# A change to a kernel

A Trainium2 kernel in Tile for eight cores. Each change is traced through the code before it is run; then its result is given, and at the end why.

## The inputs

From the reference program:

~~~python
D_MODEL = 1024
BATCH = 1
SEQ = 256
DEPTH = 2
GRID_W = 64
CTX_LEN = 256
EPS = 1e-6
ROPE_THETA = 10000.0
ROT_DIM = 32
Q_BLOCK = 128
DA_HEADS = 6
DA_DIM = ROT_DIM
DA_VDIM = 2 * DA_DIM
DA_W = DA_HEADS * DA_VDIM
MLA_HEADS = 6
MLA_Q_RANK = 256
MLA_KV_RANK = 128
MLA_NOPE = 64
MLA_ROPE = ROT_DIM
MLA_VDIM = 64
MLA_W = MLA_HEADS * MLA_VDIM
HG_HEADS = 4
HG_KDIM = 128
HG_VDIM = 64
HG_CHUNK = 64
HG_KW = HG_HEADS * HG_KDIM
HG_VW = HG_HEADS * HG_VDIM
FORGET_FLOOR = 1e-30
D_MIX = DA_W + MLA_W + HG_VW
D_IN = 3 * DA_W + MLA_Q_RANK + MLA_KV_RANK + MLA_ROPE + 3 * HG_KW + 2 * HG_VW
D_FF = 4 * D_MODEL
N_MOD = 6
kernel_name = 'hybrid_parallel_group_dit_block'
_drawn_inputs = setup_float32
def setup_float32(seed: int = 0) -> dict:
    key = jax.random.key(0)
    ks = jax.random.split(key, 24)
    f32 = jnp.float32
    def nrm(k, shape, scale):
        return jax.random.normal(k, shape, f32) * scale
    return {
        'x': nrm(ks[0], (BATCH, SEQ, D_MODEL), 1.0),
        'c': nrm(ks[1], (BATCH, D_MODEL), 1.0),
        'ctx': nrm(ks[2], (BATCH, CTX_LEN, D_MODEL), 1.0),
        'c_ctx': nrm(ks[3], (D_MODEL,), 1.0),
        'w_mod': nrm(ks[4], (DEPTH, D_MODEL, N_MOD * D_MODEL), 0.5 * D_MODEL ** -0.5),
        'b_mod': nrm(ks[5], (DEPTH, N_MOD * D_MODEL), 0.01),
        'g_mix': 1.0 + nrm(ks[6], (DEPTH, D_MODEL), 0.05),
        'g_mlp': 1.0 + nrm(ks[7], (DEPTH, D_MODEL), 0.05),
        'w_in': nrm(ks[8], (DEPTH, D_MODEL, D_IN), D_MODEL ** -0.5),
        'w_out': nrm(ks[9], (DEPTH, D_MIX, D_MODEL), D_MIX ** -0.5),
        'da_lambda': nrm(ks[10], (DEPTH, 4, DA_DIM), 0.1),
        'da_subln_g': 1.0 + nrm(ks[11], (DEPTH, DA_VDIM), 0.05),
        'mla_g_cq': 1.0 + nrm(ks[12], (DEPTH, MLA_Q_RANK), 0.05),
        'mla_g_ckv': 1.0 + nrm(ks[13], (DEPTH, MLA_KV_RANK), 0.05),
        'mla_w_uq': nrm(ks[14], (DEPTH, MLA_Q_RANK, MLA_HEADS * (MLA_NOPE + MLA_ROPE)), MLA_Q_RANK ** -0.5),
        'mla_w_ukv': nrm(ks[15], (DEPTH, MLA_KV_RANK, MLA_HEADS * (MLA_NOPE + MLA_VDIM)), MLA_KV_RANK ** -0.5),
        'hg_lower_bounds': 1.0 + nrm(ks[16], (2, DEPTH, HG_KW), 0.1),
        'hg_norm_g': 1.0 + nrm(ks[17], (DEPTH, HG_VDIM), 0.05),
        'w_ff1': nrm(ks[18], (DEPTH, D_MODEL, D_FF), D_MODEL ** -0.5),
        'w_ff2': nrm(ks[19], (DEPTH, D_FF, D_MODEL), D_FF ** -0.5),
        'g_final': 1.0 + nrm(ks[20], (D_MODEL,), 0.05),
    }
def setup_float32(seed=0):
    import zlib
    import numpy as np
    out = dict(_drawn_inputs(seed))
    spreads = {}
    factors = {'g_mix': 3.174,
     'da_lambda': 5.566,
     'da_subln_g': 5.664,
     'mla_g_cq': 8.0,
     'mla_g_ckv': 8.0,
     'hg_lower_bounds': 8.0,
     'hg_norm_g': 8.0}
    for name, (base, spread) in spreads.items():
        noise = np.random.default_rng([zlib.crc32(name.encode()), seed]).standard_normal(out[name].shape)
        drawn = base * np.exp(spread * noise) if base else spread * noise
        out[name] = jnp.asarray(drawn.astype(out[name].dtype))
    for name, factor in factors.items():
        out[name] = (out[name] * factor).astype(out[name].dtype)
    return out
def setup_inputs():
    return {k: jnp.asarray(v).astype(jnp.bfloat16) for k, v in setup_float32(0).items()}
~~~

## The kernel

This version passes the check below. Parts that the changes do not touch are left out, as marked.

~~~python
import math
import numpy as np
import ml_dtypes
from concourse import mybir, bass
AF = mybir.ActivationFunctionType
ALU = mybir.AluOpType
AX = mybir.AxisListType
BF = mybir.dt.bfloat16
HF = mybir.dt.float16
F32 = mybir.dt.float32
ALL = ("core_a", "core_b", "hbm")
GROUPS = [list(range(8))]
EPS = 1e-6
T = 32
LNF = math.log(1e-30)
LV = (1, 2, 4, 8, 16, 32, 64)
def input_shard_spec():
    return {
        "w_mod": (None, None, ALL),
        "b_mod": (None, ALL),
        "w_ff1": (None, None, ALL),
        "w_ff2": (None, ALL, None),
    }
def _const_tables():
    cols = {}
    parts = []
    n = 0
    def add(name, a):
        nonlocal n
        cols[name] = (n, n + a.shape[1])
        parts.append(a.astype(np.float32))
        n += a.shape[1]
    add("ident", np.eye(128))
    blk = np.zeros((128, 128))
    blk[:64, :64] = 1
    blk[64:, 64:] = 1
    add("blk64", blk)
    rot32 = np.zeros((32, 32))
    for d in range(32):
        if (d % 16) < 8:
            rot32[d + 8, d] = -1.0
        else:
            rot32[d - 8, d] = 1.0
    for nm, base in (("q", 0), ("k", 64)):
        sel = np.zeros((128, 128))
        rot = np.zeros((128, 128))
        for c in range(2):
            for d in range(32):
                sel[base + 32 * c + d, 64 * c + d] = 1.0
            rot[base + 32 * c: base + 32 * c + 32, 64 * c: 64 * c + 32] = rot32
        add("sel" + nm, sel)
        add("rot" + nm, rot)
    r = np.zeros((128, 32))
    r[:32] = rot32
    add("rot32", r)
    s = np.arange(128)[:, None]
    for B in LV:
        j = np.arange(64)[None, :]
        b, i = j // B, j % B
        same = (s // (2 * B)) == b
        up = (s % (2 * B)) >= B
        add("m%d" % B, (same & ~up).astype(np.float32))
    add("flip", np.eye(128)[::-1])
    return np.concatenate(parts, axis=1).astype(np.float16), cols
def _rope_tables():
    tok = np.arange(256)
    inv = (10000.0 ** (-np.arange(8, dtype=np.float32) / 8)).astype(np.float32)
    row = (tok // 64).astype(np.float32)
    col = (tok % 64).astype(np.float32)
    p = np.arange(128) % 32
    ax, f = p // 16, p % 8
    pos = np.where(ax[:, None] == 0, row[None, :], col[None, :]).astype(np.float32)
    ang = pos * inv[f][:, None]
    return np.concatenate([np.cos(ang), np.sin(ang)], axis=1).astype(np.float32)
def kernel(tc, ins, outs):
    nc = tc.nc
    from contextlib import ExitStack
    es = ExitStack()
    with es:
        W = es.enter_context(tc.sbuf_pool(name="w", bufs=1))
        WK = es.enter_context(tc.sbuf_pool(name="wk", bufs=2))
        PS = es.enter_context(tc.psum_pool(name="ps", bufs=3))
        PSH = es.enter_context(tc.psum_pool(name="psh", bufs=2))
        PSA = es.enter_context(tc.psum_pool(name="psa", bufs=1))
        K(nc, tc, ins, outs, W, WK, PS, PSH, PSA).run()
class K:
    def __init__(self, nc, tc, ins, outs, W, WK, PS, PSH, PSA):
        self.nc, self.tc, self.ins, self.out = nc, tc, ins, outs[0]
        self.W, self.WK, self.PS, self.PSH, self.PSA = W, WK, PS, PSH, PSA
    def mm(self, out, lhsT, rhs, start=False, stop=True):
        self.nc.tensor.matmul(out, lhsT=lhsT, rhs=rhs, start=start, stop=stop, skip_group_check=True)
    def zero(self, ps, n, p0=0, p1=128):
        self.mm(ps, self.zeros[:, 0:p1 - p0], self.zeros[:, 0:n], start=True)
    def ps(self, dt=F32, n=512):
        return self.PS.tile([128, n], dt, name="mm", tag="mm")
    def acc(self, kind):
        return self.PSA.tile([128, 512], F32, name="acc" + kind, tag="acc" + kind)
    def wk(self, shape, dt, name, bufs=None):
        return self.WK.tile(shape, dt, name=name, tag=name, **({"bufs": bufs} if bufs else {}))
    def bcast(self, dst, src, pattern_in, pattern_out, stream=None, kind="repeat"):
        with self.tc.collective(replica_groups=GROUPS, shared_outs=[dst], sems=1, stream=stream) as cc:
            inc = cc.remote_dma_broadcast_einops(dst, src, remote_sem=cc.sems[0], **{kind: pattern_in + " -> " + pattern_out})
            cc.wait_inc(cc.sems[0], inc, acquire=[dst])
    def ld(self, out, src, ax=None, n=1):
        if n == 1:
            return self.nc.sync.dma_start(out=out, in_=src)
        w = out.shape[ax] // n
        for i in range(n):
            c = (slice(None),) * ax + (slice(i * w, (i + 1) * w),)
            self.nc.sync.dma_start(out=out[c], in_=src[c])
    def load_first(self):
        nc, W, ins = self.nc, self.W, self.ins
        self.pid = pid = nc.sync.partition_id()
        tab, self.cc = _const_tables()
        self.cin = W.tile([128, 8, 2], BF, name="cin")
        self.ld(self.cin[:, :, 0], ins["c_ctx"].rearrange("(p k) -> p k", p=128))
        self.ld(self.cin[:, :, 1], ins["c"][0].rearrange("(p k) -> p k", p=128))
        self.wmod, self.bmod, self.wl = [None, None], [None, None], [None, None]
        self.load_mod(0)
        self.xo = W.tile([64, 1024], BF, name="xo")
        self.ld(self.xo[0:32, :], ins["ctx"][0, bass.ds(pid * 32, 32), :])
        self.ld(self.xo[32:64, :], ins["x"][0, bass.ds(pid * 32, 32), :])
        self.ctab = W.tile([128, tab.shape[1]], HF, name="ctab")
        self.ld(self.ctab[:], nc.inline_tensor(tab, name="ctab_d")[:])
        gm = self.gm = W.tile([128, 5, 8], BF, name="gm")
        for l in range(2):
            self.ld(gm[:, l, :], ins["g_mix"][l].rearrange("(k p) -> p k", p=128))
            self.ld(gm[:, 2 + l, :], ins["g_mlp"][l].rearrange("(k p) -> p k", p=128))
        self.ld(gm[:, 4, :], ins["g_final"].rearrange("(k p) -> p k", p=128))
        self.load_layer_a(0)
    def load_mod(self, l):
        v = self.ins["w_mod"][l].rearrange("(p k) c -> p k c", p=128)
        self.wmod[l] = self.WK.tile([128, 8, 768], BF, name=f"wmod{l}", tag="wmod", bufs=1)
        self.ld(self.wmod[l], v, 1, 8)
        self.bmod[l] = self.W.tile([128, 6], BF, name=f"bmod{l}")
        self.ld(self.bmod[l][:], self.ins["b_mod"][l].rearrange("(i p) -> p i", p=128))
    def load_layer_a(self, l):
        nc, W, ins, pid = self.nc, self.W, self.ins, self.pid
        d = self.wl[l] = {}
        v = ins["w_in"][l].rearrange("(k p) c -> p k c", p=128)
        def tl(name, shape, dt=BF):
            d[name] = W.tile(shape, dt, name=f"{name}{l}")
            return d[name]
        wlat = tl("wlat", [128, 8, 416])
        self.ld(wlat, v[:, :, 1152:1568], 1, 8)
        wA = tl("wA", [128, 8, 128])
        self.ld(wA[:, :, 0:64], v[:, :, bass.ds(pid * 64, 64)])
        self.ld(wA[:, :, 64:128], v[:, :, bass.ds(pid * 64 + 384, 64)])
        wV = tl("wV", [128, 8, 128])
        self.ld(wV[:, :, 0:64], v[:, :, bass.ds(pid * 64 + 768, 64)])
        self.ld(wV[:, :, 64:128], v[:, :, bass.ds((pid // 2) * 64 + 3104, 64)])
        wZ = tl("wZ", [128, 8, 128])
        self.ld(wZ[:, :, 0:64], v[:, :, bass.ds(pid * 64 + 2080, 64)])
        self.ld(wZ[:, :, 64:128], v[:, :, bass.ds(pid * 64 + 2592, 64)])
        wQ = tl("wQ", [128, 8, 64])
        self.ld(wQ[:], v[:, :, bass.ds(pid * 64 + 1568, 64)])
        if l == 0:
            rt = nc.inline_tensor(_rope_tables(), name="rope_d")
            self.rope = W.tile([128, 512], F32, name="rope")
            self.ld(self.rope[:], rt[:])
            self.ropeo = W.tile([32, 2, T], F32, name="ropeo")
            self.ld(self.ropeo[:, 0, :], rt[0:32, bass.ds(pid * 32, 32)])
            self.ld(self.ropeo[:, 1, :], rt[0:32, bass.ds(pid * 32 + 256, 32)])
        sv = tl("sv", [128, 8])
        self.ld(sv[:, 0:2], ins["mla_g_cq"][l].rearrange("(k p) -> p k", p=128))
        self.ld(sv[:, 2:3], ins["mla_g_ckv"][l].rearrange("(k p) -> p k", p=128))
        if l:
            for dr in range(2):
                self.ld(sv[64 * dr:64 * dr + 64, 3:5], ins["hg_lower_bounds"][dr, :, bass.ds(pid * 64, 64)].rearrange("y p -> p y"))
        for h in range(2):
            self.ld(sv[64 * h:64 * h + 64, 5:6], ins["da_subln_g"][l].rearrange("(p o) -> p o", o=1))
        self.ld(sv[64:128, 6:7], ins["hg_norm_g"][l].rearrange("(p o) -> p o", o=1))
        wuq = tl("wuq", [128, 2, 576])
        self.ld(wuq[:], ins["mla_w_uq"][l].rearrange("(k p) c -> p k c", p=128))
        wukv = tl("wukv", [128, 768])
        self.ld(wukv[:], ins["mla_w_ukv"][l])
        lamr = tl("lamr", [128, 128])
        self.ld(lamr[:], ins["da_lambda"][l].rearrange("a b -> (a b)").partition_broadcast(128))
        wgate = tl("wgate", [128, 8, 256])
        self.ld(wgate, v[:, :, 3360:3616], 1, 2)
    def load_layer_b(self, l):
        ins = self.ins
        d = self.wl[l]
        wo = d["wo"] = self.WK.tile([128, 8, 1024], BF, name=f"wo{l}", tag="wo", bufs=1)
        src = ins["w_out"][l]
        for i in range(2):
            c = slice(512 * i, 512 * i + 512)
            self.ld(wo[0:64, 0:4, c], src[0:256, c].rearrange("(j p) c -> p j c", p=64), 1, 2)
            self.ld(wo[64:128, 0:4, c], src[768:1024, c].rearrange("(j p) c -> p j c", p=64), 1, 2)
            self.ld(wo[:, 4:8, c], src[256:768, c].rearrange("(j p) c -> p j c", p=128), 1, 4)
        w1 = d["w1"] = self.WK.tile([128, 8, 512], BF, name=f"w1{l}", tag="w1", bufs=1)
        self.ld(w1, ins["w_ff1"][l].rearrange("(k p) c -> p k c", p=128), 1, 8)
        w2 = d["w2"] = self.WK.tile([128, 4, 1024], BF, name=f"w2{l}", tag="w2", bufs=1)
        for i in range(2):
            c = slice(512 * i, 512 * i + 512)
            self.ld(w2[:, :, c], ins["w_ff2"][l].rearrange("(k p) c -> p k c", p=128)[:, :, c], 1, 4)
    def gate_loads(self, src):
        t = self.wk([1, 16], src.dtype, "junk", bufs=4)
        return self.nc.sync.dma_start(out=t[:], in_=src)
    def setup(self):
        nc, W = self.nc, self.W
        nc.scalar.preload_act_table_set("natural_log_exp_and_others")
        self.zeros = W.tile([128, 512], BF, name="zeros")
        nc.vector.memset(self.zeros[:], 0.0)
        self.ones = W.tile([128, 128], BF, name="ones")
        nc.vector.memset(self.ones[:], 1.0)
        self.epsb = W.tile([128, 1], F32, name="epsb")
        nc.vector.memset(self.epsb[:], EPS)
        self.epsy = W.tile([128, 1], F32, name="epsy")
        nc.vector.memset(self.epsy[:], EPS / 4096)
        self.zb = W.tile([128, 1], F32, name="zb")
        nc.vector.memset(self.zb[:], 0.0)
        self.onerow = W.tile([128, 1], F32, name="onerow")
        nc.vector.memset(self.onerow[:], 0.0)
        nc.vector.memset(self.onerow[32:33, :], 64.0)
        nc.vector.memset(self.onerow[96:97, :], 64.0)
        self.load_first()
        self.identb = W.tile([128, 128], BF, name="identb")
        self.ident = self.ctab[:, self.cc["ident"][0]:self.cc["ident"][1]]
        nc.vector.tensor_copy(self.identb[:], self.ident)
        e = self.wk([128, 16], F32, "ce")
        cin = self.cin[:].rearrange("p k g -> p (k g)")
        nc.scalar.activation(e[:], cin, AF.Exp, scale=-1.0)
        nc.vector.tensor_scalar(e[:], e[:], 1.0, None, ALU.add)
        nc.vector.reciprocal(e[:], e[:])
        self.sc = W.tile([128, 8, 2], HF, name="sc")
        nc.vector.tensor_tensor(self.sc[:].rearrange("p k g -> p (k g)"), e[:], cin, ALU.mult)
        self.xT = [W.tile([128, 8, T], F32, name=f"xT{g}") for g in range(2)]
        pt = self.ps(BF, 1024)
        for k in range(8):
            nc.tensor.transpose(pt[:, k * 64:(k + 1) * 64], self.xo[0:64, k * 128:(k + 1) * 128], self.identb[0:64, 0:64])
        for g in range(2):
            nc.vector.tensor_copy(self.xT[g][:], pt[:, 0:512].rearrange("p (k g t) -> p g k t", k=8, g=2)[:, g])
    def tab(self, name):
        a, b = self.cc[name]
        return self.ctab[:, a:b]
    def mods(self, l):
        nc, W = self.nc, self.W
        ps = self.ps()
        for i in range(6):
            for k in range(8):
                self.mm(ps[:, 2 * i:2 * i + 2], self.wmod[l][:, k, i * 128:(i + 1) * 128], self.sc[:, k, :], start=(k == 0))
        own = W.tile([128, 6, 2], F32, name=f"modown{l}")
        nc.vector.tensor_tensor(own[:], ps[:, 0:12].rearrange("p (i g) -> p i g", g=2),
                                self.bmod[l][:].unsqueeze(2).to_broadcast([128, 6, 2]), ALU.add)
        m = W.tile([128, 8, 12], F32, name=f"mod{l}")
        self.bcast(m[:], own[:].rearrange("p i g -> p (i g)"), "R p c", "S p R c", stream="m")
        yield 4.5
        mv = m[:].rearrange("p r c -> p (r c)").rearrange("p (j k g) -> p j k g", j=6, g=2)
        A = W.tile([128, 2, 8, 2], F32, name=f"modA{l}")
        for u, (jj, gi) in enumerate(((1, l), (4, 2 + l))):
            nc.vector.scalar_tensor_tensor(A[:, u], mv[:, jj], 1.0, self.gm[:, gi, :].unsqueeze(2).to_broadcast([128, 8, 2]),
                                           ALU.add, ALU.mult)
        self.mod[l] = mv
        self.modA[l] = A
        yield 0.3
        yield ("set", f"mod{l}")
    def layer_prep(self, l):
        nc, W = self.nc, self.W
        d = self.wl[l]
        li = 0.8 - 0.6 * math.exp(-0.3 * l)
        t = self.wk([128, 2, 32], F32, "lamt")
        lv = d["lamr"][:].rearrange("p (a b c) -> p a b c", a=2, b=2)
        nc.vector.tensor_tensor(t[:], lv[:, :, 0, :], lv[:, :, 1, :], ALU.mult)
        s = self.wk([128, 2], F32, "lams")
        nc.vector.tensor_reduce(s[:], t[:], AX.X, ALU.add)
        nc.scalar.activation(s[:], s[:], AF.Exp)
        nl = d["nlam"] = W.tile([128, 1], F32, name=f"nlam{l}")
        nc.vector.scalar_tensor_tensor(nl[:], s[:, 1:2], -li, s[:, 0:1], ALU.add, ALU.subtract)
        lb = d["lb"] = W.tile([128, 2], F32, name=f"lb{l}")
        if l == 0:
            nc.vector.memset(lb[:, 0:1], 0.0)
        else:
            nc.vector.tensor_tensor(lb[:, 1:2], d["sv"][:, 3:4], d["sv"][:, 4:5], ALU.subtract)
            nc.scalar.activation(lb[:, 1:2], lb[:, 1:2], AF.Exp)
            nc.vector.tensor_scalar(lb[:, 1:2], lb[:, 1:2], 1.0, None, ALU.add)
            nc.vector.reciprocal(lb[:, 0:1], lb[:, 1:2])
        nc.vector.tensor_scalar(lb[:, 1:2], lb[:, 0:1], -1.0, 1.0, ALU.mult, ALU.add)
        gv = d["gv"] = self.W.tile([128, 3], F32, name=f"gv{l}")
        nc.vector.tensor_scalar(gv[:, 0:1], d["sv"][:, 5:6], 1.0 - li, None, ALU.mult)
        nc.vector.tensor_copy(gv[0:64, 1:2], gv[0:64, 0:1])
        nc.vector.tensor_copy(gv[64:128, 1:2], d["sv"][64:128, 6:7])
        gf = d["gf"] = W.tile([128, 3], F32, name=f"gf{l}")
        nc.vector.tensor_copy(gf[:], d["sv"][:, 0:3])
        pt = self.ps(BF, 1024)
        for h in range(6):
            nc.tensor.transpose(pt[0:64, h * 128:(h + 1) * 128], d["wukv"][:, h * 128:h * 128 + 64], self.identb[:])
        wk = d["wukT"] = W.tile([64, 6, 128], BF, name=f"wukT{l}")
        nc.vector.tensor_copy(wk[:].rearrange("p h c -> p (h c)"), pt[0:64, 0:768])
    def norm(self, l, g, u):
        nc = self.nc
        x = self.xT[g]
        A, B = (lambda: self.modA[l][:, u, :, g].unsqueeze(2).to_broadcast([128, 8, T]),
                lambda: self.mod[l][:, 3 * u, :, g].unsqueeze(2).to_broadcast([128, 8, T]))
        early = l == 0 and u == 0
        sq = self.wk([128, 8, T], BF, "nsq")
        nc.scalar.activation(sq[:], x[:], AF.Square)
        xa = self.wk([128, 8, T], F32, "nxa")
        if not early:
            nc.vector.tensor_tensor(xa[:], x[:], A(), ALU.mult)
        yield 0.5
        ps = self.ps()
        for k in range(8):
            self.mm(ps[:, 0:T], self.ones[:], sq[:, k, :], start=(k == 0))
        r = self.rstd(ps[:, 0:T], 1.0 / 1024, [128, T], "nr")
        yield 1.1
        rb = r[:].unsqueeze(1).to_broadcast([128, 8, T])
        nc.vector.tensor_tensor(xa[:], x[:] if early else xa[:], rb, ALU.mult)
        if early:
            yield ("wait", f"mod{l}")
            nc.vector.tensor_tensor(xa[:], xa[:], A(), ALU.mult)
        h = self.W.tile([128, 8, T], BF if u else HF, name=f"h{l}{g}{u}")
        nc.vector.tensor_tensor(h[:], xa[:], B(), ALU.add)
        yield 0.8
        return h
    def recip(self, out, src):
        self.nc.scalar.activation(out, src, AF.Ln)
        self.nc.scalar.activation(out, out, AF.Exp, scale=-1.0)
    def rstd(self, src, scale, shape, name, eps=None):
        nc = self.nc
        r = self.wk(shape, F32, name)
        p = shape[0]
        nc.scalar.activation(r[:], src, AF.Ln, bias=(eps or self.epsb)[0:p, :], scale=scale)
        nc.scalar.activation(r[:], r[:], AF.Exp, scale=-0.5)
        return r
    def latents(self, l, g, h, need_q):
        nc, d = self.nc, self.wl[l]
        ps = self.ps()
        pl = ps[:].rearrange("p (c t) -> p c t", t=T)
        for c in range(4):
            if c < 2 and not need_q:
                continue
            lo, hi = (128 * c, 128 * c + 128) if c < 3 else (384, 416)
            for k in range(8):
                self.mm(pl[0:hi - lo, c, :], d["wlat"][:, k, lo:hi], h[:, k, :], start=(k == 0))
        c0 = 0 if need_q else 2
        sq = self.wk([128, 3, T], BF, "lsq")
        if need_q:
            nc.scalar.activation(sq[:, 0:2, :], pl[:, 0:2, :], AF.Square, scale=1.0 / 16)
        nc.scalar.activation(sq[:, 2, :], pl[:, 2, :], AF.Square, scale=128 ** -0.5)
        yield 1.8
        p2 = self.ps()
        for c in range(c0, 3):
            self.mm(p2[:, (c // 2) * T:(c // 2 + 1) * T], self.ones[:], sq[:, c, :], start=(c in (c0, 2)))
        s0 = (c0 // 2) * T
        r = self.rstd(p2[:, s0:2 * T], 1.0, [128, 2 * T - s0], f"lr{need_q}")
        yield 0.8
        lat = self.W.tile([128, 2, T], HF, name=f"lat{l}{g}")
        nc.vector.memset(lat[:, 1, :], 0.0)
        nc.vector.memset(lat[32:33, 1, :], 64.0)
        nc.vector.scalar_tensor_tensor(lat[:, 0, :], pl[:, 2, :], d["gf"][:, 2:3], r[:, T - s0:2 * T - s0], ALU.mult, ALU.mult)
        if g == 0:
            nc.scalar.copy(lat[0:32, 1, :], pl[0:32, 3, :])
        else:
            self.rope_small(lat[0:32, 1, :], pl[0:32, 3, :], 1)
        latg = self.W.tile([128, 2, 8, T], HF, name=f"latg{l}{g}")
        self.bcast(latg[:], lat[:], "R p a t", "S p a R t", stream=f"l{g}")
        yield ("spawn", self.ckt_of(l, g, latg))
        yield 0.6
        if need_q:
            yield from self.queries(l, g, pl, r)
    def ckt_of(self, l, g, latg):
        nc = self.nc
        yield 3.0
        ckt = self.W.tile([128, 2, 128], HF, name=f"ckt{l}{g}")
        pt = self.ps(HF, 1024)
        for j in range(2):
            nc.tensor.transpose(pt[:, j * 128:(j + 1) * 128], latg[:, 0, 4 * j:4 * j + 4, :].rearrange("p r t -> p (r t)"), self.ident)
        nc.vector.tensor_copy(ckt[:].rearrange("p j c -> p (j c)"), pt[:, 0:256])
        self.latg[l, g], self.ckt[l, g] = latg, ckt
        yield ("set", f"lat{l}{g}")
    def queries(self, l, g, pl, r):
# ... lines 373 to 375 left out
            nc.vector.scalar_tensor_tensor(cqn[:, c, :], pl[:, c, :], d["gf"][:, c:c + 1], r[:, 0:T], ALU.mult, ALU.mult)
# ... lines 377 to 388 left out
        qr = self.W.tile([33, 192], HF, name=f"qr{l}{g}")
# ... lines 390 to 397 left out
        qa = self.W.tile([128, 192], HF, name=f"qa{l}{g}")
# ... lines 399 to 401 left out
        yield ("set", f"q{l}{g}")
    def rope_small(self, dst, src, nh):
        nc = self.nc
        b = self.wk([32, 192], HF, "rsb")[:, 0:nh * T]
        nc.scalar.copy(b, src)
        pr = self.ps()
        self.mm(pr[0:32, 0:nh * T], self.tab("rot32")[0:32, :], b, start=True)
        t1 = self.wk([32, 192], F32, "rs1", bufs=1)[:, 0:nh * T]
        t2 = self.wk([32, 192], F32, "rs2", bufs=1)[:, 0:nh * T]
        v = lambda a: a.rearrange("p (h t) -> p h t", t=T)
        cs = lambda i: self.ropeo[:, i, :].unsqueeze(1).to_broadcast([32, nh, T])
        nc.vector.tensor_tensor(v(t1), v(src), cs(0), ALU.mult)
        nc.vector.tensor_tensor(v(t2), v(pr[0:32, 0:nh * T]), cs(1), ALU.mult)
        nc.vector.tensor_tensor(dst, t1, t2, ALU.add)
    def gate(self, l, g, h):
        nc, d = self.nc, self.wl[l]
        ps = self.ps()
        for hh in range(4):
            for k in range(8):
                self.mm(ps[64:128, hh * T:(hh + 1) * T], d["wgate"][:, k, hh * 64:hh * 64 + 64], h[:, k, :], start=(k == 0))
        yield 1.4
        e = self.wk([128, 128], F32, "ge")
        nc.vector.tensor_scalar(e[64:128, :], ps[64:128, 0:128], -80.0, None, ALU.max)
        nc.scalar.activation(e[64:128, :], e[64:128, :], AF.Exp, scale=-1.0)
        nc.scalar.activation(e[64:128, :], e[64:128, :], AF.Ln, bias=1.0)
        nc.scalar.activation(e[64:128, :], e[64:128, :], AF.Exp, scale=-1.0)
        sg = self.W.tile([128, 128], F32, name=f"sg{l}{g}")
        nc.vector.tensor_tensor(sg[64:128, :], e[64:128, :], ps[64:128, 0:128], ALU.mult)
        self.sg[l, g] = sg
        yield 0.5
    def proj(self, l, g, hT, need_q):
        nc, d = self.nc, self.wl[l]
        rhs = lambda k: hT[:, k, :]
        P = {}
        ps = self.ps()
        for k in range(8):
            self.mm(ps[:, 0:256], d["wA"][:, k, :], rhs(k), start=(k == 0))
        Kt = self.W.tile([128, 256], HF, name=f"Kt{l}{g}")
        Qt = self.W.tile([128, 256], HF, name=f"Qt{l}{g}")
# ... lines 441 to 449 left out
        for i, (nm, t) in enumerate((("q", Qt), ("k", Kt))):
            if nm == "q" and not need_q:
                continue
            self.mm(p2[:, i * 256:(i + 1) * 256], self.tab("sel" + nm), a[:], start=True, stop=(g == 0))
            if g == 1:
                self.mm(p2[:, i * 256:(i + 1) * 256], self.tab("rot" + nm), b[:])
            nc.scalar.activation(t[0:97, :], p2[0:97, i * 256:(i + 1) * 256], AF.Identity,
                                 bias=(self.onerow if nm == "k" else self.zb)[0:97, :])
        self.Kt[l, g], self.Qt[l, g] = Kt, Qt
        yield 1.2
        Va = self.W.tile([128, 2, 128], HF, name=f"Va{l}{g}")
        hV = self.W.tile([128, 2, 64], HF, name=f"hV{l}{g}")
        nc.vector.memset(Va[:, :, 64:128], 64.0)
        pv = self.ps()
        for j in range(2):
            for k in range(8):
                self.mm(pv[:, j * 128:(j + 1) * 128], hT[:, k, 128 * j:128 * j + 128], d["wV"][:, k, :], start=(k == 0))
        pvv = pv[:, 0:256].rearrange("p (j c) -> p j c", j=2)
        nc.scalar.copy(Va[:, :, 0:64], pvv[:, :, 0:64])
        nc.vector.tensor_copy(hV[:], pvv[:, :, 64:128])
        self.Va[l, g] = Va
        yield ("set", f"kv{l}{g}")
        yield 2.0
        hVr = self.W.tile([128, 2, 64], HF, name=f"hVr{l}{g}")
# ... lines 474 to 491 left out
        KF = self.W.tile([128, 256], HF, name=f"KF{l}{g}")
        nc.vector.tensor_scalar(KF[:], f[:], -1.0, 1.0, ALU.mult, ALU.add)
        P["f"], P["KF"] = f, KF
        yield 1.0
        if need_q:
            pq = self.ps()
            for k in range(8):
                self.mm(pq[0:64, 0:256], d["wQ"][:, k, :], rhs(k), start=(k == 0))
            qs = self.wk([128, 256], HF, "qs")
            nc.scalar.copy(qs[0:64, :], pq[0:64, 0:256])
            nc.scalar.copy(qs[64:128, :], pq[0:64, 0:256][:, ::-1])
            kb = self.wk([64, 256], HF, "kb")
            nc.scalar.copy(kb[:], KF[64:128, ::-1])
            nc.gpsimd.tensor_tensor(kb[:], kb[:], KF[0:64, :], ALU.add)
            QG = self.W.tile([128, 2, 256], HF, name=f"QG{l}{g}")
            nc.gpsimd.memset(QG[:], 0.0)
            for dd in range(2):
                rr = slice(64 * dd, 64 * dd + 64)
                nc.gpsimd.tensor_tensor(QG[rr, dd, :], qs[rr, :], f[rr, :], ALU.mult)
            P["qs"], P["kb"], P["QG"] = qs, kb, QG
        yield 1.0
        return P
    def hg(self, l, g, P, need_q):
        nc = self.nc
        KF, Tt = P["KF"], P["f"]
        hV, hVr = self.hV[l, g], self.hVr[l, g]
        Ts = [Tt]
        for B in LV:
            nb = 128 // B
            tv = Ts[-1][:, 0:2 * nb].rearrange("p (b h) -> p b h", h=2)
            Tn = self.wk([128, nb], F32, f"T{B}")
            nc.gpsimd.tensor_tensor(Tn[:], tv[:, :, 0], tv[:, :, 1], ALU.mult)
            Ts.append(Tn)
        if need_q:
            QG = P["QG"]
# ... lines 527 to 532 left out
            MA = self.wk([128, 256], HF, "MA", bufs=3)
            nc.vector.tensor_tensor(MA[:].rearrange("p (j c) -> p j c", j=2), ph[:, 0:256].rearrange("p (j c) -> p j c", j=2),
                                    self.ident.unsqueeze(1).to_broadcast([128, 2, 128]), ALU.mult)
            def diag(MA=MA):
                for j in range(2):
                    self.mm(o[:, j * 128:(j + 1) * 128], hV[:, j, :], MA[:, j * 128:(j + 1) * 128])
            after = diag
            yield 0.4
        for u, B in enumerate(LV + (128,)):
# ... lines 542 to 544 left out
            if need_q:
                ph = self.hgp()
                MA = self.wk([128, 256], HF, "MA", bufs=3)
                if B < 128:
                    for j in range(2):
                        c = slice(j * 128, (j + 1) * 128)
                        self.mm(ph[:, c].rearrange("p (d b i) -> p d b i", d=2, i=B), KF[:, c],
                                QG[:, :, c].rearrange("p d (b h i) -> p d b h i", h=2, i=B)[:, :, :, 1, :], start=True)
                else:
                    self.mm(ph[:, 0:256].rearrange("p (d c) -> p d c", d=2), KF[:, 0:128], QG[:, :, 128:256], start=True)
            kv = v(KF[:])[:, :, 0, :]
            if g == 0 or B < 128:
                nc.vector.tensor_tensor(kv, kv, tv[:, :, 1:2].to_broadcast([128, nb, B]), ALU.mult)
            if need_q and (g == 1 or B < 128):
                for dd in range(2):
                    rr = slice(64 * dd, 64 * dd + 64)
                    qv = v(QG[rr, dd, :])[:, :, 1, :]
                    nc.gpsimd.tensor_tensor(qv, qv, tv[rr, :, 0:1].to_broadcast([64, nb, B]), ALU.mult)
            if need_q:
                if B < 128:
                    mk = self.tab("m%d" % B).unsqueeze(1).to_broadcast([128, 4, 64])
                    nc.vector.tensor_tensor(MA[:].rearrange("p (d c) -> p d c", c=64),
                                            ph[:, 0:256].rearrange("p (d c) -> p d c", c=64), mk, ALU.mult)
                else:
                    nc.scalar.copy(MA[:], ph[:, 0:256])
                after()
                def after(MA=MA, B=B, v=v):
                    if B == 128:
                        self.mm(o[:, 128:256], hV[:, 0, :], MA[:, 0:128])
                        self.mm(o[:, 0:128], hVr[:, 0, :], MA[:, 128:256][:, ::-1])
                        return
                    bi = lambda ap: ap.rearrange("p (b i) -> p b i", i=B)
                    for j in range(2):
                        m = lambda x, d: MA[:, x * 128 + d * 64:x * 128 + d * 64 + 64]
                        oo = v(o[:, j * 128:(j + 1) * 128])
                        self.mm(oo[:, :, 1, :], hV[:, j, :], bi(m(j, 0)))
                        self.mm(oo[:, :, 0, :], hVr[:, 1 - j, :], bi(m(1 - j, 1))[:, ::-1, ::-1])
# ... lines 582 to 589 left out
        else:
            yield ("wait", f"kfc{l}")
            KFc = self.KFc[l]
            MX = self.wk([128, 2, 512], HF, "MX", bufs=1)
# ... lines 594 to 606 left out
    def hgp(self):
        return self.PSH.tile([128, 512], F32, name="hgp", tag="hgp")
    def da(self, l, g):
        nc, d, ys = self.nc, self.wl[l], self.ys[l, g]
        yield ("wait", f"kv{l}0")
        if g:
            yield ("wait", f"da{l}0") if l == 0 else 0.0
        kgs = (0,) if g == 0 else (0, 1)
        nk = 256 * len(kgs)
        Q = self.Qt[l, g]
# ... lines 617 to 635 left out
        OT = self.acc("d")
        self.zero(OT[:], 512)
        pend = None
        for kg in kgs:
            for c in range(2):
# ... lines 641 to 646 left out
                if pend:
                    pend()
                def pend(c=c, kg=kg, pt=pt):
                    for kt in range(2):
                        self.mm(OT[:, c * 256:(c + 1) * 256], self.Va[l, kg][:, kt, :], pt[:, kt * 256:(kt + 1) * 256])
# ... lines 652 to 664 left out
    def mla(self, l, g):
# ... lines 666 to 669 left out
        for kg in kgs:
            yield ("wait", f"lat{l}{kg}")
        if g and l == 0:
            yield ("wait", f"mla{l}0")
# ... lines 674 to 689 left out
        OL = self.acc("m")
# ... lines 691 to 706 left out
        on = self.wk([128, 192], HF, "mon")
# ... lines 708 to 711 left out
        for hh in range(6):
            self.mm(po[64 * (hh % 2):64 * (hh % 2) + 64, (hh // 2) * T:(hh // 2 + 1) * T],
                    d["wukv"][:, hh * 128 + 64:hh * 128 + 128], on[:, hh * T:(hh + 1) * T], start=True)
        Y = self.Y[l, g]
        nc.scalar.copy(Y[:, 5:8, :], po[:, 0:96].rearrange("p (c t) -> p c t", t=T))
        yield 0.5
        yield ("set", f"mla{l}{g}")
    def outproj(self, l, g, yr):
        nc, d = self.nc, self.wl[l]
        Y = self.Y[l, g]
        Y0 = self.wk([128, 6, T], F32, "Y0")
        nc.vector.memset(Y0[64:128, 4:6, :], 0.0)
        nc.scalar.copy(Y0[0:64, :, :], yr[0:64, 0:6, :])
        hv = yr[64:128, :, :].rearrange("p (h k) t -> p h k t", k=2)
        nc.vector.tensor_tensor(Y0[64:128, 0:4, :], hv[:, :, 0, :], hv[:, :, 1, :], ALU.add)
        sq = self.wk([128, 6 * T], BF, "ysq")
        nc.scalar.activation(sq[:], Y0[:].rearrange("p a t -> p (a t)"), AF.Square)
        yield 0.8
        ps = self.ps()
        self.mm(ps[:, 0:192], self.tab("blk64"), sq[:], start=True)
        r = self.rstd(ps[:, 0:192], 1.0 / 64, [128, 192], "yr", self.epsy)
        yield 0.9
        rv = r[:].rearrange("p (a t) -> p a t", t=T)
        gv = d["gv"]
        nc.vector.scalar_tensor_tensor(Y[0:64, 0:5, :], Y0[0:64, 0:5, :], gv[0:64, 1:2], rv[0:64, 0:5, :], ALU.mult, ALU.mult)
        nc.vector.scalar_tensor_tensor(Y[64:128, 4, :], Y0[0:64, 5, :], gv[0:64, 1:2], rv[0:64, 5, :], ALU.mult, ALU.mult)
        t = self.wk([128, 4, T], F32, "yt")
# ... lines 739 to 748 left out
    def resid(self, l, g, po, j):
        nc = self.nc
        t = self.wk([128, 8, T], F32, "rt", bufs=1)
        nc.vector.tensor_tensor(t[:], po[:, 0:256].rearrange("p (d t) -> p d t", t=T),
                                self.mod[l][:, j, :, g].unsqueeze(2).to_broadcast([128, 8, T]), ALU.mult)
        nc.vector.tensor_tensor(self.xT[g][:], self.xT[g][:], t[:], ALU.add)
    def mlp(self, l, g):
# ... lines 756 to 768 left out
        sd = self.WK.tile([128, 8, 8, T], HF, name=f"sd{l}{g}", tag="sd", bufs=2)
# ... lines 770 to 782 left out
        rc = self.WK.tile([128, 8, 8 * T], HF, name=f"rc{l}{g}", tag="rc", bufs=2)
# ... lines 784 to 790 left out
    def gather_h(self, l, g, h, u):
        hT = self.WK.tile([128, 8, 8 * T], BF if u else HF, name=f"hT{l}{g}{u}", tag="hT", bufs=3)
        self.bcast(hT[:].rearrange("p k (r t) -> p k r t", t=T), h[:], "R p k t", "S p k R t", stream=f"g{g}")
        return hT
    def stream(self, g):
        for l in range(2):
            need = not (l == 1 and g == 0)
            if l:
                yield ("wait", f"mod{l}")
            h = yield from self.norm(l, g, 0)
            hT = self.gather_h(l, g, h, 0)
            yield ("spawn", self.latents(l, g, h, need))
            if need:
                yield ("spawn", self.gate(l, g, h))
            yield 3.6
            P = yield from self.proj(l, g, hT, need)
            if g:
                self.load_more(l)
            if not need:
                yield from self.hg(l, g, P, need)
                return
            self.ys[l, g] = self.W.tile([128, 256], HF, name=f"ys{l}{g}")
            self.Y[l, g] = self.W.tile([128, 8, T], HF, name=f"Y{l}{g}")
# ... lines 814 to 820 left out
            yr = self.W.tile([128, 8, T], HF, name=f"yr{l}{g}")
            self.bcast(yr[:], self.ys[l, g][:].rearrange("p (s t) -> p s t", t=T), "R p S t", "S p R t", stream=f"y{g}", kind="rearrange")
            yield 2.3
            yield ("wait", f"mla{l}{g}")
            yield from self.outproj(l, g, yr)
            yield from self.mlp(l, g)
        self.final()
    def load_more(self, l):
        with self.tc.issue_after(self.gate_loads(self.Kt[l, 1][0:1, 0:16]).ins):
            self.load_layer_b(l)
            if l == 0:
                self.load_mod(1)
                self.load_layer_a(1)
    def second(self):
        yield ("wait", "da01")
        yield from self.mods(1)
    def prep(self, l):
        if l:
            yield ("wait", "da01")
            yield 3.0
        self.layer_prep(l)
        yield 1.0
    @staticmethod
    def run_all(gens):
        act = [[0.0, i, g] for i, g in enumerate(gens)]
        n, done, blocked = len(act), {}, {}
        while act:
            cur = min(act, key=lambda a: (a[0], a[1]))
            try:
                v = next(cur[2])
            except StopIteration:
                act.remove(cur)
                continue
            if not isinstance(v, tuple):
                cur[0] += v
            elif v[0] == "spawn":
                act.append([cur[0], n, v[1]])
                n += 1
            elif v[0] == "set":
                done[v[1]] = cur[0]
                for b in blocked.pop(v[1], []):
                    b[0] = max(b[0], cur[0])
                    act.append(b)
            elif v[1] in done:
                cur[0] = max(cur[0], done[v[1]])
            else:
                act.remove(cur)
                blocked.setdefault(v[1], []).append(cur)
        assert not blocked, blocked.keys()
    def final(self):
# ... lines 871 to 874 left out
        ps = self.ps()
# ... lines 876 to 882 left out
        pt = self.ps(BF, 1024)
        for k in range(8):
            nc.tensor.transpose(pt[0:T, k * 128:(k + 1) * 128], xb[:, k, :], self.identb[:])
        orow = self.W.tile([T, 1024], BF, name="orow")
        nc.vector.tensor_copy(orow[:, 0:512], pt[0:T, 0:512])
        nc.scalar.copy(orow[:, 512:1024], pt[0:T, 512:1024])
        of = self.WK.tile([128, 8, 1024], BF, name="of", tag="wo", bufs=1)[0:T]
        self.bcast(of, orow[:], "R t c", "S t R c", stream="out")
        nc.sync.dma_start(out=self.out[0].rearrange("(r t) c -> t r c", t=T), in_=of)
    def run(self):
        self.latg, self.ckt, self.qa, self.qr, self.sg, self.Kt, self.Qt = ({} for _ in range(7))
        self.Va, self.hV, self.hVr, self.Y, self.ys, self.KFc = ({} for _ in range(6))
        self.mod, self.modA = {}, {}
        E = mybir.EngineType
        with self.tc.manual_schedule(engines={E.PE, E.Activation, E.DVE}):
            self.setup()
            self.run_all([self.mods(0), self.stream(0), self.stream(1), self.prep(0), self.second(), self.prep(1)])
~~~

## The check

Each version is built for the chip and then run in the instruction-level simulator with its race detector on. The run must end, and the outputs must be finite and agree with the reference within bounds. A version can fail by a data race, a semaphore race, a deadlock, NaN or inf, wrong values, a read of memory that it has not written, or a refusal by the build. The simulator fills memory that was never written with NaN and refuses most reads of bytes that still belong to an earlier tile. Tile gives a tile its slot at its first write; tiles of one tag take their slots in the order in which the code first writes them, while other ready work may be reordered; a deadlock over slots is found when the kernel is built.

## Change 1, to the kernel above

~~~diff
--- before.py
+++ after.py
@@ -112,72 +112,87 @@
         nc, W, ins = self.nc, self.W, self.ins
         self.pid = pid = nc.sync.partition_id()
         tab, self.cc = _const_tables()
+        self.identb = W.tile([128, 128], BF, name="identb")
         self.cin = W.tile([128, 8, 2], BF, name="cin")
         self.ld(self.cin[:, :, 0], ins["c_ctx"].rearrange("(p k) -> p k", p=128))
         self.ld(self.cin[:, :, 1], ins["c"][0].rearrange("(p k) -> p k", p=128))
-        self.wmod, self.bmod, self.wl = [None, None], [None, None], [None, None]
-        self.load_mod(0)
+        self.wmod, self.bmod = {}, {}
+        self.wl = [{}, {}]
         self.xo = W.tile([64, 1024], BF, name="xo")
         self.ld(self.xo[0:32, :], ins["ctx"][0, bass.ds(pid * 32, 32), :])
         self.ld(self.xo[32:64, :], ins["x"][0, bass.ds(pid * 32, 32), :])
+        self.ld(self.identb[:], nc.inline_tensor(np.eye(128).astype(ml_dtypes.bfloat16), name="ident_d")[:])
+        self.load_mod(0)
+        self.gm = W.tile([128, 5, 8], BF, name="gm")
+        self.load_gain(0, "g_mix", 0)
+        self.load_gain(2, "g_mlp", 0)
+        self.load_lat(0)
         self.ctab = W.tile([128, tab.shape[1]], HF, name="ctab")
-        self.ld(self.ctab[:], nc.inline_tensor(tab, name="ctab_d")[:])
-        gm = self.gm = W.tile([128, 5, 8], BF, name="gm")
-        for l in range(2):
-            self.ld(gm[:, l, :], ins["g_mix"][l].rearrange("(k p) -> p k", p=128))
-            self.ld(gm[:, 2 + l, :], ins["g_mlp"][l].rearrange("(k p) -> p k", p=128))
-        self.ld(gm[:, 4, :], ins["g_final"].rearrange("(k p) -> p k", p=128))
-        self.load_layer_a(0)
+        self.ctab_d = nc.inline_tensor(tab, name="ctab_d")
+        self.rope_d = nc.inline_tensor(_rope_tables(), name="rope_d")
+        self.rope = W.tile([128, 512], F32, name="rope")
+        self.ropeo = W.tile([32, 2, T], F32, name="ropeo")
+    def load_gain(self, i, name, l=None):
+        src = self.ins[name] if l is None else self.ins[name][l]
+        self.ld(self.gm[:, i, :], src.rearrange("(k p) -> p k", p=128))
+    def tl(self, l, name, shape, dt=BF):
+        self.wl[l][name] = self.W.tile(shape, dt, name=f"{name}{l}")
+        return self.wl[l][name]
     def load_mod(self, l):
         v = self.ins["w_mod"][l].rearrange("(p k) c -> p k c", p=128)
         self.wmod[l] = self.WK.tile([128, 8, 768], BF, name=f"wmod{l}", tag="wmod", bufs=1)
         self.ld(self.wmod[l], v, 1, 8)
         self.bmod[l] = self.W.tile([128, 6], BF, name=f"bmod{l}")
         self.ld(self.bmod[l][:], self.ins["b_mod"][l].rearrange("(i p) -> p i", p=128))
-    def load_layer_a(self, l):
-        nc, W, ins, pid = self.nc, self.W, self.ins, self.pid
-        d = self.wl[l] = {}
-        v = ins["w_in"][l].rearrange("(k p) c -> p k c", p=128)
-        def tl(name, shape, dt=BF):
-            d[name] = W.tile(shape, dt, name=f"{name}{l}")
-            return d[name]
-        wlat = tl("wlat", [128, 8, 416])
-        self.ld(wlat, v[:, :, 1152:1568], 1, 8)
-        wA = tl("wA", [128, 8, 128])
+    def win(self, l):
+        return self.ins["w_in"][l].rearrange("(k p) c -> p k c", p=128)
+    def load_lat(self, l):
+        ins = self.ins
+        wlat = self.tl(l, "wlat", [128, 8, 416])
+        self.ld(wlat, self.win(l)[:, :, 1152:1568], 1, 8)
+        sv = self.tl(l, "sv", [128, 8])
+        self.ld(sv[:, 0:2], ins["mla_g_cq"][l].rearrange("(k p) -> p k", p=128))
+        self.ld(sv[:, 2:3], ins["mla_g_ckv"][l].rearrange("(k p) -> p k", p=128))
+    def load_qkv(self, l):
+        v, pid = self.win(l), self.pid
+        wA = self.tl(l, "wA", [128, 8, 128])
         self.ld(wA[:, :, 0:64], v[:, :, bass.ds(pid * 64, 64)])
         self.ld(wA[:, :, 64:128], v[:, :, bass.ds(pid * 64 + 384, 64)])
-        wV = tl("wV", [128, 8, 128])
+        if l == 0:
+            rt = self.rope_d
+            self.ld(self.ctab[:], self.ctab_d[:])
+            self.ld(self.ropeo[:, 0, :], rt[0:32, bass.ds(pid * 32, 32)])
+            self.ld(self.ropeo[:, 1, :], rt[0:32, bass.ds(pid * 32 + 256, 32)])
+        wV = self.tl(l, "wV", [128, 8, 128])
         self.ld(wV[:, :, 0:64], v[:, :, bass.ds(pid * 64 + 768, 64)])
         self.ld(wV[:, :, 64:128], v[:, :, bass.ds((pid // 2) * 64 + 3104, 64)])
-        wZ = tl("wZ", [128, 8, 128])
+    def load_rest(self, l):
+        ins, v, pid, sv = self.ins, self.win(l), self.pid, self.wl[l]["sv"]
+        wukv = self.tl(l, "wukv", [128, 768])
+        self.ld(wukv[:], ins["mla_w_ukv"][l])
+        wuq = self.tl(l, "wuq", [128, 2, 576])
+        self.ld(wuq, ins["mla_w_uq"][l].rearrange("(k p) c -> p k c", p=128), 1, 2)
+        if l == 0:
+            self.ld(self.rope[:], self.rope_d[:])
+        wZ = self.tl(l, "wZ", [128, 8, 128])
         self.ld(wZ[:, :, 0:64], v[:, :, bass.ds(pid * 64 + 2080, 64)])
         self.ld(wZ[:, :, 64:128], v[:, :, bass.ds(pid * 64 + 2592, 64)])
-        wQ = tl("wQ", [128, 8, 64])
+        wQ = self.tl(l, "wQ", [128, 8, 64])
         self.ld(wQ[:], v[:, :, bass.ds(pid * 64 + 1568, 64)])
-        if l == 0:
-            rt = nc.inline_tensor(_rope_tables(), name="rope_d")
-            self.rope = W.tile([128, 512], F32, name="rope")
-            self.ld(self.rope[:], rt[:])
-            self.ropeo = W.tile([32, 2, T], F32, name="ropeo")
-            self.ld(self.ropeo[:, 0, :], rt[0:32, bass.ds(pid * 32, 32)])
-            self.ld(self.ropeo[:, 1, :], rt[0:32, bass.ds(pid * 32 + 256, 32)])
-        sv = tl("sv", [128, 8])
-        self.ld(sv[:, 0:2], ins["mla_g_cq"][l].rearrange("(k p) -> p k", p=128))
-        self.ld(sv[:, 2:3], ins["mla_g_ckv"][l].rearrange("(k p) -> p k", p=128))
         if l:
             for dr in range(2):
                 self.ld(sv[64 * dr:64 * dr + 64, 3:5], ins["hg_lower_bounds"][dr, :, bass.ds(pid * 64, 64)].rearrange("y p -> p y"))
         for h in range(2):
             self.ld(sv[64 * h:64 * h + 64, 5:6], ins["da_subln_g"][l].rearrange("(p o) -> p o", o=1))
         self.ld(sv[64:128, 6:7], ins["hg_norm_g"][l].rearrange("(p o) -> p o", o=1))
-        wuq = tl("wuq", [128, 2, 576])
-        self.ld(wuq[:], ins["mla_w_uq"][l].rearrange("(k p) c -> p k c", p=128))
-        wukv = tl("wukv", [128, 768])
-        self.ld(wukv[:], ins["mla_w_ukv"][l])
-        lamr = tl("lamr", [128, 128])
+        lamr = self.tl(l, "lamr", [128, 128])
         self.ld(lamr[:], ins["da_lambda"][l].rearrange("a b -> (a b)").partition_broadcast(128))
-        wgate = tl("wgate", [128, 8, 256])
-        self.ld(wgate, v[:, :, 3360:3616], 1, 2)
+        wgate = self.tl(l, "wgate", [128, 8, 256])
+        self.ld(wgate, v[:, :, 3360:3616], 1, 4)
+        if l == 0:
+            self.load_gain(1, "g_mix", 1)
+            self.load_gain(3, "g_mlp", 1)
+            self.load_gain(4, "g_final")
     def load_layer_b(self, l):
         ins = self.ins
         d = self.wl[l]
@@ -196,7 +211,7 @@
             self.ld(w2[:, :, c], ins["w_ff2"][l].rearrange("(k p) c -> p k c", p=128)[:, :, c], 1, 4)
     def gate_loads(self, src):
         t = self.wk([1, 16], src.dtype, "junk", bufs=4)
-        return self.nc.sync.dma_start(out=t[:], in_=src)
+        return self.nc.sync.dma_start(out=t[:, 0:src.shape[1]], in_=src)
     def setup(self):
         nc, W = self.nc, self.W
         nc.scalar.preload_act_table_set("natural_log_exp_and_others")
@@ -215,9 +230,7 @@
         nc.vector.memset(self.onerow[32:33, :], 64.0)
         nc.vector.memset(self.onerow[96:97, :], 64.0)
         self.load_first()
-        self.identb = W.tile([128, 128], BF, name="identb")
         self.ident = self.ctab[:, self.cc["ident"][0]:self.cc["ident"][1]]
-        nc.vector.tensor_copy(self.identb[:], self.ident)
         e = self.wk([128, 16], F32, "ce")
         cin = self.cin[:].rearrange("p k g -> p (k g)")
         nc.scalar.activation(e[:], cin, AF.Exp, scale=-1.0)
@@ -243,6 +256,9 @@
         own = W.tile([128, 6, 2], F32, name=f"modown{l}")
         nc.vector.tensor_tensor(own[:], ps[:, 0:12].rearrange("p (i g) -> p i g", g=2),
                                 self.bmod[l][:].unsqueeze(2).to_broadcast([128, 6, 2]), ALU.add)
+        if l == 0:
+            with self.tc.issue_after(self.gate_loads(own[0:1, :, :].rearrange("p i g -> p (i g)")).ins):
+                self.load_qkv(0)
         m = W.tile([128, 8, 12], F32, name=f"mod{l}")
         self.bcast(m[:], own[:].rearrange("p i g -> p (i g)"), "R p c", "S p R c", stream="m")
         yield 4.5
@@ -259,6 +275,15 @@
         nc, W = self.nc, self.W
         d = self.wl[l]
         li = 0.8 - 0.6 * math.exp(-0.3 * l)
+        gf = d["gf"] = W.tile([128, 3], F32, name=f"gf{l}")
+        nc.vector.tensor_copy(gf[:], d["sv"][:, 0:3])
+        yield 1.5
+        pt = self.ps(BF, 1024)
+        for h in range(6):
+            nc.tensor.transpose(pt[0:64, h * 128:(h + 1) * 128], d["wukv"][:, h * 128:h * 128 + 64], self.identb[:])
+        wk = d["wukT"] = W.tile([64, 6, 128], BF, name=f"wukT{l}")
+        nc.vector.tensor_copy(wk[:].rearrange("p h c -> p (h c)"), pt[0:64, 0:768])
+        yield 4.0
         t = self.wk([128, 2, 32], F32, "lamt")
         lv = d["lamr"][:].rearrange("p (a b c) -> p a b c", a=2, b=2)
         nc.vector.tensor_tensor(t[:], lv[:, :, 0, :], lv[:, :, 1, :], ALU.mult)
@@ -280,13 +305,6 @@
         nc.vector.tensor_scalar(gv[:, 0:1], d["sv"][:, 5:6], 1.0 - li, None, ALU.mult)
         nc.vector.tensor_copy(gv[0:64, 1:2], gv[0:64, 0:1])
         nc.vector.tensor_copy(gv[64:128, 1:2], d["sv"][64:128, 6:7])
-        gf = d["gf"] = W.tile([128, 3], F32, name=f"gf{l}")
-        nc.vector.tensor_copy(gf[:], d["sv"][:, 0:3])
-        pt = self.ps(BF, 1024)
-        for h in range(6):
-            nc.tensor.transpose(pt[0:64, h * 128:(h + 1) * 128], d["wukv"][:, h * 128:h * 128 + 64], self.identb[:])
-        wk = d["wukT"] = W.tile([64, 6, 128], BF, name=f"wukT{l}")
-        nc.vector.tensor_copy(wk[:].rearrange("p h c -> p (h c)"), pt[0:64, 0:768])
     def norm(self, l, g, u):
         nc = self.nc
         x = self.xT[g]
@@ -346,8 +364,8 @@
         r = self.rstd(p2[:, s0:2 * T], 1.0, [128, 2 * T - s0], f"lr{need_q}")
         yield 0.8
         lat = self.W.tile([128, 2, T], HF, name=f"lat{l}{g}")
-        nc.vector.memset(lat[:, 1, :], 0.0)
-        nc.vector.memset(lat[32:33, 1, :], 64.0)
+        nc.gpsimd.memset(lat[:, 1, :], 0.0)
+        nc.gpsimd.memset(lat[32:33, 1, :], 64.0)
         nc.vector.scalar_tensor_tensor(lat[:, 0, :], pl[:, 2, :], d["gf"][:, 2:3], r[:, T - s0:2 * T - s0], ALU.mult, ALU.mult)
         if g == 0:
             nc.scalar.copy(lat[0:32, 1, :], pl[0:32, 3, :])
@@ -415,6 +433,7 @@
         nc.vector.tensor_tensor(dst, t1, t2, ALU.add)
     def gate(self, l, g, h):
         nc, d = self.nc, self.wl[l]
+        yield 11.0 if l == 0 else 1.0
         ps = self.ps()
         for hh in range(4):
             for k in range(8):
@@ -459,7 +478,7 @@
         yield 1.2
         Va = self.W.tile([128, 2, 128], HF, name=f"Va{l}{g}")
         hV = self.W.tile([128, 2, 64], HF, name=f"hV{l}{g}")
-        nc.vector.memset(Va[:, :, 64:128], 64.0)
+        nc.gpsimd.memset(Va[:, :, 64:128], 64.0)
         pv = self.ps()
         for j in range(2):
             for k in range(8):
@@ -502,12 +521,12 @@
             nc.scalar.copy(qs[64:128, :], pq[0:64, 0:256][:, ::-1])
             kb = self.wk([64, 256], HF, "kb")
             nc.scalar.copy(kb[:], KF[64:128, ::-1])
-            nc.gpsimd.tensor_tensor(kb[:], kb[:], KF[0:64, :], ALU.add)
+            nc.vector.tensor_tensor(kb[:], kb[:], KF[0:64, :], ALU.add)
             QG = self.W.tile([128, 2, 256], HF, name=f"QG{l}{g}")
             nc.gpsimd.memset(QG[:], 0.0)
             for dd in range(2):
                 rr = slice(64 * dd, 64 * dd + 64)
-                nc.gpsimd.tensor_tensor(QG[rr, dd, :], qs[rr, :], f[rr, :], ALU.mult)
+                (nc.vector if dd else nc.gpsimd).tensor_tensor(QG[rr, dd, :], qs[rr, :], f[rr, :], ALU.mult)
             P["qs"], P["kb"], P["QG"] = qs, kb, QG
         yield 1.0
         return P
@@ -559,7 +578,7 @@
                 for dd in range(2):
                     rr = slice(64 * dd, 64 * dd + 64)
                     qv = v(QG[rr, dd, :])[:, :, 1, :]
-                    nc.gpsimd.tensor_tensor(qv, qv, tv[rr, :, 0:1].to_broadcast([64, nb, B]), ALU.mult)
+                    (nc.vector if dd else nc.gpsimd).tensor_tensor(qv, qv, tv[rr, :, 0:1].to_broadcast([64, nb, B]), ALU.mult)
             if need_q:
                 if B < 128:
                     mk = self.tab("m%d" % B).unsqueeze(1).to_broadcast([128, 4, 64])
@@ -720,7 +739,7 @@
         nc, d = self.nc, self.wl[l]
         Y = self.Y[l, g]
         Y0 = self.wk([128, 6, T], F32, "Y0")
-        nc.vector.memset(Y0[64:128, 4:6, :], 0.0)
+        nc.gpsimd.memset(Y0[64:128, 4:6, :], 0.0)
         nc.scalar.copy(Y0[0:64, :, :], yr[0:64, 0:6, :])
         hv = yr[64:128, :, :].rearrange("p (h k) t -> p h k t", k=2)
         nc.vector.tensor_tensor(Y0[64:128, 0:4, :], hv[:, :, 0, :], hv[:, :, 1, :], ALU.add)
@@ -798,6 +817,9 @@
             if l:
                 yield ("wait", f"mod{l}")
             h = yield from self.norm(l, g, 0)
+            if g and l == 0:
+                with self.tc.issue_after(self.gate_loads(h[0:1, 0, 0:16]).ins):
+                    self.load_rest(0)
             hT = self.gather_h(l, g, h, 0)
             yield ("spawn", self.latents(l, g, h, need))
             if need:
@@ -830,7 +852,9 @@
             self.load_layer_b(l)
             if l == 0:
                 self.load_mod(1)
-                self.load_layer_a(1)
+                self.load_lat(1)
+                self.load_qkv(1)
+                self.load_rest(1)
     def second(self):
         yield ("wait", "da01")
         yield from self.mods(1)
@@ -838,8 +862,9 @@
         if l:
             yield ("wait", "da01")
             yield 3.0
-        self.layer_prep(l)
-        yield 1.0
+        else:
+            yield 5.8
+        yield from self.layer_prep(l)
     @staticmethod
     def run_all(gens):
         act = [[0.0, i, g] for i, g in enumerate(gens)]
~~~

### Trace

1. Hunks in diff order.
 - `load_first`: `identb` becomes a DMA of a bf16 identity. `load_mod(0)` moves after `xo`. `load_layer_a` becomes `load_lat`, `load_qkv`, `load_rest`; `wl` starts as `[{}, {}]`; `ctab`, `rope`, `ropeo` are declared but loaded later.
 - `gate_loads`: slices the junk tile by `src.shape[1]`.
 - `setup`: drops the DVE copy into `identb`.
 - `mods`: for l=0, gates `load_qkv(0)` on `own`.
 - `layer_prep`: now a generator, `gf` first, then `wukT` (one `mm` bank), then the rest.
 - `latents`, `proj`, `outproj`: memsets move to GpSimd.
 - `gate`: starts 11.0 or 1.0 later.
 - `proj`/`hg`: `kb` and the dd=1 halves of `QG` go to DVE.
 - `stream`: gates `load_rest(0)` on h of g=1.
 - `load_more`, `prep`: follow the split.

2. Is `identb` written before use? `self.ld(self.identb[:], nc.inline_tensor(np.eye(128).astype(ml_dtypes.bfloat16)...` is traced in `load_first`, before the `pt` transposes of `xo` in `setup`. Source and tile are both bf16, so no cast is asked of an SP DMA, and `ml_dtypes` is imported. `self.ident = self.ctab[...]` is only a view and reads nothing.

3. Is `ctab` read before its load is traced? `run_all` takes the smallest (time, index), so `mods(0)` runs first at 0.0: it reads `wmod`, `sc`, `bmod`, writes `own`, then traces `load_qkv(0)` (wA, ctab, ropeo, wV). The streams' norms at 0.0, 0.5 and 1.6 use `self.ones`, not `ctab`. The first printed readers, `rope_small` and `ckt_of`, run at 8.2 and later. Closed by the first `next` of generator 0.

4. Can that gate close a cycle? The junk DMA waits for `own`, which waits for `wmod0`, `bmod0`, `cin`. Those are traced ahead and outside the `issue_after`. PE before `own` has only the `xo` transposes (identb) and the mods matmuls; ACT and DVE need nothing from `load_qkv`. No cycle.

5. Shapes of the gates. `own[0:1,:,:]` rearranged is [1,12] fp32 into `t[:, 0:12]`; `h[0:1,0,0:16]` is [1,16] fp16; the two `Kt` gates are [1,16]. That is four junk tiles for `bufs=4`, so none waits for a slot. An fp32 junk row adds 32 bytes a slot at most; no space sum is needed.

6. Times for layer 0. At 4.5 mods builds A from gm rows 0 and 2 (both loaded in `load_first`); `mod0` is set at 4.8. Streams write h at 4.8 and resume at 5.6. Stream 0 spawns latents and gate. Stream 1 then traces `load_rest(0)` before its own spawns. prep(0) resumes at 5.8: `gf` reads `sv[:,0:3]`, loaded by `load_lat(0)`. At 7.3 it transposes `wukv`, traced at 5.6. At 11.3 it reads `lamr` and sv columns 5 and 6, also traced at 5.6. Since sv keeps one tile under `wl[0]["sv"]`, both loaders write the same name.

7. Are the products ready for their readers? `gf` (5.8) is read at 5.6+1.8+0.8=8.2. `wukT` (7.3) could first be read by `queries` at 8.8. `lb` (11.3): the forget-gate code is left out, but sits after `yield 1.2` and `yield 2.0`, so at 9.2+3.2=12.4 or later. `rope` and `wZ` (5.6) precede `proj` at 9.2. `nlam` (11.3): `da` spawns in left-out lines after `proj` returns, so at 14.4 or later. The margins for `lb` and `nlam` hold however many yields are hidden, since hidden yields only add time.

8. Is `sg` late? `gate` now starts at 16.6 and sets `self.sg` in the step at 18.0. The use is in left-out lines of `outproj`, after its yields 0.8 and 0.9. Lower bound for that step: 14.4 + 0.4 (hg) + 2.3 + 1.7 = 18.8, without any hidden hg yield. 18.0 is earlier, so both the dictionary entry and the write exist.

9. Layer 1, with z the time of `da01`. `load_more(0)` traces lat, qkv and rest for l=1 right after stream 1's `proj`, before `da01` can be set. `mods(1)` reads gm rows 1 and 3, loaded in `load_rest(0)`; row 4 too. `gf` comes at z+3, `wukT` at z+4.5, `lb` at z+8.5. `mod1` is set at z+4.8, so h is ready no earlier than z+7.2, `gf` is read at z+9.8, `lb` at z+7.2+3.6+3.2=z+14. The gate, one unit after latents, precedes outproj. All ordered.

10. PSUM `mm`, three banks. At 5.6 pl0 and pl1 take two and stay until the `cqn` reads at 8.8. At 7.3 `pt` takes the third and its DVE copy follows in the same step. p2 of g=0 and g=1 at 7.4 are each read by ACT in the same step, and `pr` at 8.2 likewise. So the third bank is always freed by an instruction earlier in the program than the next claimant. PE waits for `wukv` in 7.3; that load hangs on h of g=1, already earlier on DVE, so no cycle.

11. At 16.6 both gates hold a bank until 18.0. Does a concurrent step need two? `ph` in hg uses the separate `hgp` tag, and `da` and `mla` accumulate in `acc`; their score tiles are in left-out lines. The gate reads on DVE need only the gate matmuls. A deadlock would need two more `mm` banks held at once in that window, by one step or by two; nothing printed shows that.

12. GpSimd memsets. `lat[:,1,:]` and then `lat[32:33,1,:]` overlap at partition 32, which one Q7 core owns, so it runs in that core's order. The ACT or DVE write to `lat[0:32,1]` follows under Tile's tracked dependency. `Va[:, :, 64:128]` and `Y0[64:128,4:6]` are SBUF, legal for GpSimd. Y0's third tile waits for the first to be released by earlier ACT and DVE reads, which do not depend on it.

13. The DVE halves. `QG[64:128,1,:]`, `qs[64:128]` and `f[64:128]` all start in quadrant 2; `kb` and `KF[0:64]` both in quadrant 0. The Trainium skill's hang clause for Vector instructions needs two SBUF inputs starting in different quadrants, which these lack. In the loop `qv` and `tv[rr,...]` start at 64. The in-place multiply follows the matmul reading QG in program order, so the write-after-read is tracked. At B=128, g=1, nb=1 and `tv[rr,:,0:1]` broadcasts to [64,1,128]. DVE waits for GpSimd's QG memset and `Tn`; the `kv` multiply already waits for `Tn` in most trips.

14. Split loads: `wuq` with axis 1, n=2 gives width 1 of 2; `wgate` n=4 gives width 2 of 8; both cover the tile. `wA`, `wV`, `wZ`, `wQ` keep their columns.

15. Weighing: no fault found. The riskiest new access is `sg`, delayed to 18.0 against a read at 18.8 or later; the yields 2.3, 0.8 and 0.9 close it. The remaining doubt is the bank pressure of the two late gates beside left-out lines. The forecast is that the version passes.

Verdict before the run: it passes the check (chance of passing: 85 in 100).

### Result

The version passed the check.

## Why change 1 passed

A near version read memory that it had not written, or went out of bounds:

~~~text
concourse.bass_interp.WorkerFailure: Worker process crashed during simulation: 1 (exit code 1), 2 (exit code 1), 3 (exit code 1), 4 (exit code 1), 5 (exit code 1), 6 (exit code 1)
Worker 1 raised RuntimeError: Attempt to read data for sbuf tensor gm_147 (id: 17) accessed memory that's uninitialized
(The other workers' errors are in this exception's `raised`, and on stderr.)
~~~

From that version to this one:

~~~diff
--- before.py
+++ after.py
@@ -126,4 +126,5 @@
         self.gm = W.tile([128, 5, 8], BF, name="gm")
         self.load_gain(0, "g_mix", 0)
+        self.load_gain(2, "g_mlp", 0)
         self.load_lat(0)
         self.ctab = W.tile([128, tab.shape[1]], HF, name="ctab")
@@ -190,5 +191,4 @@
         self.ld(wgate, v[:, :, 3360:3616], 1, 4)
         if l == 0:
-            self.load_gain(2, "g_mlp", 0)
             self.load_gain(1, "g_mix", 1)
             self.load_gain(3, "g_mlp", 1)
~~~

The easiest place to break is `gm`, whose five rows are now loaded in different places. Tile orders a read only after writes traced before it, because its dependencies come from the access history. So each row must be loaded earlier in the schedule of `run_all` than its first reader.

`mods(0)` resumes at 4.5 and, through `((1, l), (4, 2 + l))`, reads rows 0 and 2 when it builds `modA`. `load_rest(0)` is traced only when stream 1 holds `h`: the norm waits for `mod0` (set at 4.8) and then yields 0.8, which gives 5.6. A row 2 load left there comes after its reader.

The near version had `self.load_gain(2, "g_mlp", 0)` in `load_rest`. Its run reports an uninitialized read of `gm_147`. The message names the tensor but not the row or the instruction; the pair is the row 2 read at 4.5 and the load at 5.6, since that load is the only line that differs between the two versions.

Here the line stands in `load_first`, ahead of every generator. Rows 1 and 3 may stay in `load_rest(0)`, as `mods(1)` waits for `da01`. The time order comes from the code, and the uninitialized read from the message.

The trace in hindsight. The forecast was right. Step 6 decided it: "gm rows 0 and 2 (both loaded in `load_first`)". Step 15 instead ranks `sg` as riskiest.

Step 12 is false in "overlap at partition 32, which one Q7 core owns": cores count from the operand's start, so `lat[:, 1, :]` reaches partition 32 on core 2 and `lat[32:33, 1, :]` on core 0. Whether a wait separates the two is not printed, and a chip run is not run.

Step 10 is false in "`pr` at 8.2 likewise", after "read by ACT": `pr` is read by `nc.vector.tensor_tensor`.

Step 11 is false in "The gate reads on DVE need only the gate matmuls": the last of them, the multiply into `sg`, also reads `e`, which three ACT activations write first, so the release of the bank waits for ACT too.

Steps 7, 8 and 11 rest partly on left-out lines (`da` spawn, the `hg` call, the `sg` use, score tiles). The pass settles the bank doubt for the build and simulator.

To carry over. When one tile's loads are split between an early loader and a gated one, list which rows each reader takes and check that every such load is traced before that reader in the generator schedule.
